# A change to a kernel

A Trainium2 kernel in raw Bass. Each change is traced through the code before it is run; then its result is given, and at the end why.

## The inputs

From the reference program:

~~~python
D_MODEL = 1024
BATCH = 1
SEQ = 512
DEPTH = 2
GRID_W = 64
Q_BLOCK = 128
ROPE_THETA = 10000.0
EPS = 1e-6
N_HEADS_A = 8
N_KV_A = 2
GROUP_A = N_HEADS_A // N_KV_A
HEAD_DIM_A = 64
WIDTH_A = N_HEADS_A * HEAD_DIM_A
N_HEADS_B = 8
Q_LORA = 384
KV_LORA = 256
QK_NOPE = 64
QK_ROPE = 32
V_DIM_B = 64
WIDTH_B = N_HEADS_B * V_DIM_B
IN_SIZES = (WIDTH_A, N_KV_A * HEAD_DIM_A, N_KV_A * HEAD_DIM_A, Q_LORA, KV_LORA, QK_ROPE, D_MODEL, D_MODEL)
IN_COLS = sum(IN_SIZES)
N_MOD = 6
N_EXPERTS = 16
N_GROUPS = 4
EXPERTS_PER_GROUP = N_EXPERTS // N_GROUPS
TOP_K = 2
D_EXPERT = 512
MOE_BLOCK = 128
kernel_name = "hybrid_gqa_mla_grouped_moe_encoder"
_drawn_inputs = setup_inputs
def setup_inputs(seed: int = 0) -> dict:
    key = jax.random.key(seed)
    ks = jax.random.split(key, 22)
    f32 = jnp.float32
    nrm = lambda k, shape, s: jax.random.normal(k, shape, f32) * s
    gain = lambda k, shape: 1.0 + 0.01 * jax.random.normal(k, shape, f32)
    return {
        "x": nrm(ks[0], (BATCH, SEQ, D_MODEL), 1.0),
        "c": nrm(ks[1], (BATCH, D_MODEL), 1.0),
        "w_ada": nrm(ks[2], (DEPTH, D_MODEL, N_MOD * D_MODEL), 0.5 * D_MODEL ** -0.5),
        "b_ada": nrm(ks[3], (DEPTH, N_MOD * D_MODEL), 0.01),
        "norm1": gain(ks[4], (DEPTH, D_MODEL)),
        "w_in": nrm(ks[5], (DEPTH, D_MODEL, IN_COLS), D_MODEL ** -0.5),
        "q_norm_a": gain(ks[6], (DEPTH, HEAD_DIM_A)),
        "k_norm_a": gain(ks[7], (DEPTH, HEAD_DIM_A)),
        "q_a_norm": gain(ks[8], (DEPTH, Q_LORA)),
        "kv_norm": gain(ks[9], (DEPTH, KV_LORA)),
        "w_q_b": nrm(ks[10], (DEPTH, Q_LORA, N_HEADS_B * (QK_NOPE + QK_ROPE)), Q_LORA ** -0.5),
        "w_kv_b": nrm(ks[11], (DEPTH, KV_LORA, N_HEADS_B * (QK_NOPE + V_DIM_B)), KV_LORA ** -0.5),
        "w_proj_a": nrm(ks[12], (DEPTH, WIDTH_A, D_MODEL), WIDTH_A ** -0.5),
        "w_proj_b": nrm(ks[13], (DEPTH, WIDTH_B, D_MODEL), WIDTH_B ** -0.5),
        "w_o": nrm(ks[14], (DEPTH, D_MODEL, D_MODEL), D_MODEL ** -0.5),
        "norm2": gain(ks[15], (DEPTH, D_MODEL)),
        "w_router": nrm(ks[16], (D_MODEL, N_EXPERTS), D_MODEL ** -0.5),
        "router_bias": nrm(ks[17], (N_EXPERTS,), 0.01),
        "w1": nrm(ks[18], (DEPTH, N_EXPERTS, D_MODEL, D_EXPERT), D_MODEL ** -0.5),
        "w3": nrm(ks[19], (DEPTH, N_EXPERTS, D_MODEL, D_EXPERT), D_MODEL ** -0.5),
        "w2": nrm(ks[20], (DEPTH, N_EXPERTS, D_EXPERT, D_MODEL), D_EXPERT ** -0.5),
        "norm_f": gain(ks[21], (D_MODEL,)),
    }
def setup_inputs(seed=0):
    import zlib
    import numpy as np
    out = dict(_drawn_inputs(seed))
    spreads = {}
    factors = {'norm1': 5.885,
     'q_norm_a': 8.0,
     'k_norm_a': 8.0,
     'q_a_norm': 8.0,
     'kv_norm': 8.0,
     'norm_f': 5.486}
    for name, (base, spread) in spreads.items():
        noise = np.random.default_rng([zlib.crc32(name.encode()), seed]).standard_normal(out[name].shape)
        drawn = base * np.exp(spread * noise) if base else spread * noise
        out[name] = __import__('jax').numpy.asarray(drawn.astype(out[name].dtype))
    for name, factor in factors.items():
        out[name] = (out[name] * factor).astype(out[name].dtype)
    return out
~~~

## The kernel

This version passes the check below. Parts that the changes do not touch are left out, as marked.

~~~python
from contextlib import ExitStack
import numpy as np
import concourse.bass as bass
from concourse import mybir
P = 128
D = 1024
SEQ = 512
NT = SEQ // P
NC = D // P
DEPTH = 2
NMOD = 6
GRID_W = 64
THETA = 10000.0
EPS = 1e-6
HD = 64
# ... lines 16 to 20 left out
Z_ITEMS = ((0, 512), (512, 256), (768, 384), (1152, 288))
Z_V, Z_QL, Z_KVL, Z_KR = 640, 768, 1152, 1408
E = 16
EG = 4
F = 512
# ... lines 26 to 52 stand in the diff
    c[:, C_UT:C_UT + P] = np.triu(np.ones((P, P), np.float32), 1)
    pos = np.arange(SEQ)
    row, col = (pos // GRID_W).astype(np.float32), (pos % GRID_W).astype(np.float32)
# ... lines 56 to 59 left out
        for at, f in ((cc, np.cos), (cs, np.sin)):
# ... lines 61 to 64 left out
    token = np.arange(NT)[None, :] * P + np.arange(P)[:, None]
    c[:, C_TK:C_TK + NT] = token
# ... lines 67 to 72 stand in the diff
    f32, i32 = mybir.dt.float32, mybir.dt.int32
    ALU = mybir.AluOpType
    ACT = mybir.ActivationFunctionType
    X = mybir.AxisListType.X
    b_ada_v = b_ada.rearrange("l (g q n) -> l g q n", q=4, n=512)
    mod_d = nc.dram_tensor("mod_d", [DEPTH, NMOD * D], f32, kind="Internal").ap()
    xn_d = nc.dram_tensor("xn_d", [SEQ, D], f32, kind="Internal").ap()
    ys_d = nc.dram_tensor("ys_d", [SEQ * 2, D], f32, kind="Internal").ap()
# ... lines 81 to 89 left out
    w1_v = w1.rearrange("l e (p c) f -> (l e) p c f", c=NC)
    w3_v = w3.rearrange("l e (p c) f -> (l e) p c f", c=NC)
    w2_v = w2.rearrange("l e (c p) n -> (l e) p c n", p=P)
    with ExitStack() as ctx:
        def sb(name, shape, dt=f32):
            return ctx.enter_context(nc.sbuf_tensor(name, shape, dt))
        def sem(name):
            return ctx.enter_context(nc.semaphore(name))
        ring = sb("ring", [P, R, 4096])
        x = sb("x", [P, NT, D])
        hT = sb("hT", [P, NC, SEQ])
        reg_a = sb("reg_a", [P, 4096])
# ... lines 102 to 105 left out
        reg_f = sb("reg_f", [P, 2048])
        cst = sb("cst", [P, C_N])
# ... lines 108 to 121 left out
        lsum = sb("lsum", [P, 4])
        linv = sb("linv", [P, 4])
# ... lines 124 to 135 stand in the diff
        sin_a = cst[:, C_SA:C_SA + 128].rearrange("p (t n) -> p t n", t=NT)
        cos_b = cst[:, C_CB:C_CB + 64].rearrange("p (t n) -> p t n", t=NT)
# ... lines 138 to 145 left out
        xg = reg_b[:, 0:2048].rearrange("p (b n) -> p b n", b=2)
        xsT = reg_b[:, 2048:4096].rearrange("p (b c n) -> p b c n", b=2, c=NC)
        u_s = reg_b[:, 4096:4608]
        sg_e = reg_b[:, 4608:5120]
        uT = reg_b[:, 5120:5632].rearrange("p (c n) -> p c n", c=4)
# ... lines 151 to 159 left out
        ysb = reg_d[:, 0:2048].rearrange("p (b n) -> p b n", b=2)
# ... lines 161 to 173 left out
        def rt(k):
            return reg_f[:, k * 64:(k + 1) * 64].rearrange("p (t e) -> p t e", t=NT)
# ... lines 176 to 184 stand in the diff
            return cur[:, 0, c:c + 1]
        def scale2(c):
            return cur[:, 3, c:c + 1]
# ... lines 188 to 193 stand in the diff
        def heads_kv(k):
            return ring[:, k % R, 3 * 384:3 * 384 + 2 * 512].rearrange("p (a n) -> p a n", a=2)
        bank = [ctx.enter_context(nc.psum_tensor(f"bank{k}", [P, 512], f32)) for k in range(8)]
# ... lines 197 to 218 left out
        cur2_s = sem("scale2_ready")
# ... lines 220 to 226 stand in the diff
        wm_s = sem("root_table_loaded")
# ... lines 228 to 230 left out
        tr_r = sem("transposes_ready")
# ... lines 232 to 258 left out
        xn_st = sem("normed_stored")
        lg_r = sem("logits_ready")
        sc_s = sem("router_scores")
        oh_s = sem("one_hots")
        rk_r = sem("ranks_ready")
# ... lines 264 to 271 stand in the diff
        u_s_s = sem("expert_hidden")
        y_r, y_e = sem("expert_out_ready"), sem("expert_out_read")
        ys_st = [sem(f"expert_out_stored{k}") for k in range(2)]
# ... lines 275 to 277 left out
        ov_sl = sem("extra_slots_of_tokens")
        ov_tp = sem("extra_table_psum_ready")
        ov_tb = sem("extra_table_ready")
# ... lines 281 to 295 left out
        def wait(eng, s, value):
            eng.wait_ge(s, value)
            eng.sem_inc(ticks, 1)
        def after(l):
# ... lines 300 to 307 stand in the diff
                    with eng.Fori(0, E) as e:
                        n = eng.value_load(cnt_i[0:1, bass.ds(e, 1)], min_val=0, max_val=SEQ)
# ... lines 310 to 313 left out
        def _(sp):
            sp.dma_start(cond[:, 0, :], c_in[0].rearrange("(p c) -> p c", c=NC)).then_inc(cond_in, 16)
            for r in range(ADA_PRE):
                sp.dma_start(slot(r, 2, AW), ada_v[0, 0][:, 2 * r:2 * r + 2, :]).then_inc(w_rdy[r], 16)
# ... lines 318 to 323 left out
            def load(k, dst_shape, src):
                a, n = dst_shape
                sp.dma_start(slot(k % R, a, n), src).then_inc(w_rdy[k % R], 16)
# ... lines 327 to 333 left out
            with sp.Fori(0, DEPTH) as l:
# ... lines 335 to 377 left out
                load(21, (4, 512), pb_v[l, :, :, 512:D])
# ... lines 379 to 433 stand in the diff
            for t in range(NT):
# ... lines 435 to 438 left out
        def _(pool):
            pool.dma_start(cst[:, :], consts).then_inc(c_in_s, 16)
# ... lines 441 to 450 left out
            with pool.Fori(0, DEPTH) as l:
# ... lines 452 to 458 left out
                for g in range(2):
                    if g == 0:
                        wait(pool, tr_r, l * TR + (TR_LAT + 5))
# ... lines 462 to 465 left out
                pool.dma_start(cur[:, 2:4, :], mod_d[l, 3 * D:5 * D].rearrange("(m p c) -> p m c", m=2, c=NC)).then_inc(cur2_ld, 16)
                wait(pool, o_e, l * UNITS + UNITS)
                pool.dma_start(g1_row, mod_d[l, 2 * D:3 * D].partition_broadcast(P)).then_inc(row_ld, 16)
                pool.dma_start(g2_row, mod_d[l, 5 * D:6 * D].partition_broadcast(P)).then_inc(row_ld, 16)
                pool.dma_start(nf_row, norm_f.partition_broadcast(P)).then_inc(row_ld, 16)
                for t in range(NT):
# ... lines 472 to 511 stand in the diff
                    pool.tensor_copy(idy[:, 0:1], table[:, bass.ds(e + E, 1)]).then_inc(ov_i, 1)
# ... lines 513 to 518 left out
                    wait(pool, ov_st, n * 16 + 16)
# ... lines 520 to 527 stand in the diff
        def _(act):
# ... lines 529 to 561 left out
            with act.Fori(0, DEPTH) as l:
# ... lines 563 to 666 left out
                act.wait_ge(lg_r, l + 1)
                A(reg_f[:, 0:64], bank[2][:, 0:64], ACT.Sigmoid).then_inc(sc_s, 1)
                def tokens_out(g, b, p0):
                    for k in range(2):
                        act.wait_ge(tr_r, g + (k + 1))
                        for c in range(4):
                            cc = 4 * k + c
# ... lines 674 to 681 stand in the diff
                    gu = g if last else g + 2
# ... lines 683 to 696 stand in the diff
                        for c in range(4):
# ... lines 698 to 701 left out
                    act.wait_ge(ov_h, n * 2 + 1)
# ... lines 703 to 709 stand in the diff
                act.wait_ge(x2, DEPTH * NT + t + 1)
# ... lines 711 to 713 left out
        def _(v):
            TT, TS, STT = v.tensor_tensor, v.tensor_scalar, v.scalar_tensor_tensor
# ... lines 716 to 723 left out
# ... lines 724 to 729 stand in the diff
            def mean_square(base, t):
                v.wait_ge(sq_s, base * NT + (t + 1))
                TS(ssq[:, t:t + 1], ssq[:, t:t + 1], 1.0 / D, EPS, ALU.mult, ALU.add).then_inc(ms_s, 1)
            def scaled(base, t):
# ... lines 734 to 736 left out
                return TS(xn[:, t, :], x[:, t, :], rstd[:, t:t + 1], None, ALU.mult).then_inc(xn_s, 1)
            def combine(layer, t):
# ... lines 739 to 741 left out
                STT(x[:, t, :], cy[t][:, 1, :], gw[:, 1, t:t + 1], x[:, t, :], ALU.mult, ALU.add).then_inc(x2, 1)
# ... lines 743 to 751 left out
            with v.Fori(0, DEPTH) as l:
# ... lines 753 to 934 left out
                with v.If(l < DEPTH - 1):
                    v.wait_ge(nb_s, l * 16 + 16)
# ... lines 937 to 966 stand in the diff
                    v.drain()
                    v.wait_ge(h3_r, at + 1)
# ... lines 969 to 990 stand in the diff
# ... lines 991 to 993 left out
                    for h in range(2):
                        v.wait_ge(ov_y, n * 2 + (h + 1))
                        cols = slice(h * 512, (h + 1) * 512)
# ... lines 997 to 1010 stand in the diff
                    combine(DEPTH - 1, t)
                if t:
# ... lines 1013 to 1017 left out
                    STT(xn[:, u, :], x[:, u, :], rstd[:, u:u + 1], nf_row, ALU.mult, ALU.mult).then_inc(out_s, 1)
        @block.tensor
        def _(pe):
# ... lines 1021 to 1045 left out
            with pe.Fori(0, DEPTH) as l:
# ... lines 1047 to 1213 left out
                logits(NT - 1).then_inc(lg_r, 1)
# ... lines 1215 to 1222 left out
                pe.wait_ge(oh_s, l + 1)
# ... lines 1224 to 1236 stand in the diff
                        pe.wait_ge(tr_e, g + (k - 1))
                        for c in range(4):
                            ins = pe.transpose(bank[(p0 + k) % 2][:, c * P:(c + 1) * P], xv[:, 4 * k + c, :], ident)
                        ins.then_inc(tr_r, 1)
                def up(tokens, w1s, w3s, s1, s3):
                    for s, bk, done in ((w1s, 4, s1), (w3s, 5, s3)):
# ... lines 1243 to 1245 left out
                        ins.then_inc(done, 1)
                def down(s, done):
                    w = slot(s, 4, D)
                    for n in range(2):
                        for c in range(4):
                            ins = pe.matmul(bank[6 + n][:, :], uT[:, c, :], w[:, c, n * 512:(n + 1) * 512],
                                            start=c == 0, stop=c == 3)
                        ins.then_inc(done, 1)
                def hidden_transposes(b):
# ... lines 1255 to 1309 stand in the diff
                    xv = xg[:, 0, :].rearrange("p (q c) -> p c q", c=NC)
# ... lines 1311 to 1315 left out
                    up(xsT[:, 0, :, :], 3, 4, ov_h, ov_h)
                    pe.wait_ge(ov_u, n + 1)
# ... lines 1318 to 1328 stand in the diff
    from concourse.bass_utils import run_bass_kernel_spmd
# ... lines 1330 to 1340 left out
~~~

## The check

Each version is built for the chip and then run in the instruction-level simulator with its race detector on. The run must end, and the outputs must be finite and agree with the reference within bounds. A version can fail by a data race, a semaphore race, a deadlock, NaN or inf, wrong values, a read of memory that it has not written, or a refusal by the build. The simulator fills memory that was never written with NaN and refuses most reads of bytes that still belong to an earlier tile.

## Change 1, to the kernel above

~~~diff
--- before.py
+++ after.py
@@ -26,27 +26,56 @@
 BIG = 3.0e38
 R = 6
 NONE = 2 * SEQ
-MIX_ITEMS = 24
-ITEMS = MIX_ITEMS + 3 * E
+ITEMS = 24
 LOADS = [2 if k in (8, 11, 16, 20) else 1 for k in range(ITEMS)]
 ADA_A, ADA_B = (4, 5, 6, 7), (9, 10, 12, 13)
 ADA_ITEM = ADA_A + ADA_B
 ADA_PRE = 4
 NX = 2 * D // P
 ADA_IN = 8
-TR = 90
+TR = 78
 UNITS = 32
+PASSES = 12
+EXPERT_RANK = (None, None, 9, 10, 0, 1, 2, 11, 12, 5, 6, 7, 8, 3, 4, 13)
+TILES = (((0, 0, 128),), ((1, 0, 128),), ((2, 0, 64), (3, 64, 64)), ((4, 0, 128),), ((5, 0, 128),), ((6, 0, 128),),
+         ((7, 0, 64), (8, 64, 64)), ((9, 0, 32), (9, 32, 32), (9, 64, 32), (10, 96, 32)), ((10, 0, 64), (11, 64, 64)),
+         ((11, 0, 32), (12, 32, 32), (12, 64, 32), (12, 96, 32)), ((13, 0, 128),),
+         ((14, 0, 32), (14, 32, 32), (14, 64, 32), (15, 96, 32)))
+RANKED = E - 2
+def rows_by_rank():
+    first, rows = [None] * RANKED, [0] * RANKED
+    for p, tiles in enumerate(TILES):
+        for j, at, n in tiles:
+            r = EXPERT_RANK[j]
+            if r is not None:
+                first[r] = p * P + at if first[r] is None else first[r]
+                rows[r] += n
+    return first, rows
+MOE_LOADS = ((0, 0, 0), (0, 1, 1), (1, 0, 2), (1, 1, 3), (0, 2, 4), (1, 2, 5),
+             (2, 0, 6), (3, 0, 7), (2, 1, 0), (3, 1, 1), (4, 0, 2), (4, 1, 3), (2, 2, 4), (3, 2, 6),
+             (5, 0, 7), (5, 1, 0), (4, 2, 1), (6, 0, 5), (6, 1, 2), (5, 2, 3),
+             (7, 0, 4), (8, 0, 6), (7, 1, 7), (8, 1, 0), (6, 2, 1),
+             (9, 0, 5), (10, 0, 2), (9, 1, 3), (10, 1, 4), (7, 2, 6), (8, 2, 0),
+             (11, 0, 7), (11, 1, 1), (9, 2, 5), (10, 2, 3), (12, 0, 0), (12, 1, 6), (11, 2, 2),
+             (13, 0, 4), (13, 1, 5), (12, 2, 7),
+             (14, 0, 0), (15, 0, 1), (14, 1, 6), (15, 1, 3), (13, 2, 4), (14, 2, 5), (15, 2, 7))
+MOE_SLOT = {(j, m): s for j, m, s in MOE_LOADS}
 TR_N1, TR_QK, TR_LAT, TR_N2, TR_X0 = 0, 8, 13, 34, 42
 TR_MLA = (18, 26)
 AW = 2048
 C_ID, C_UT, C_CA, C_SA, C_CB, C_SB, C_GW, C_EW, C_TK, C_RW, C_IO = 0, 128, 256, 384, 512, 576, 640, 644, 660, 664, 672
-C_N = 800
+C_TR, C_KE, C_P0, C_BC = 800, 816, 832, 848
+C_N = 876
 GQA_PAIRS = [(j, t) for j in range(4) for t in range(NT)]
 def slot_loads(k):
     return sum(LOADS[j] for j in range(k % R, k + 1, R))
 PRE = [1 if s < ADA_PRE else 0 for s in range(R)]
 def slot_total(s):
-    return sum(LOADS[s::R])
+    return (sum(LOADS[s::R]) if s < R else 0) + sum(1 for load in MOE_LOADS if load[2] == s)
+def moe_loads(j, m):
+    s = MOE_SLOT[j, m]
+    n = [load for load in MOE_LOADS if load[2] == s].index((j, m, s)) + 1
+    return n + (PRE[s] + sum(LOADS[s::R]) if s < R else 0)
 def constants():
     c = np.zeros((P, C_N), np.float32)
     c[:, C_ID:C_ID + P] = np.eye(P, dtype=np.float32)
@@ -67,6 +96,14 @@
     for k in range(2):
         c[:, C_RW + k * NT:C_RW + (k + 1) * NT] = 2 * token + k - NONE
     c[:, C_IO:C_IO + P] = np.arange(P)
+    for k in range(2):
+        c[:, C_TR + k * 8:C_TR + (k + 1) * 8:2] = token
+        c[:, C_TR + k * 8 + 1:C_TR + (k + 1) * 8:2] = 2 * token + k - NONE
+    c[:, C_KE:C_KE + E] = E - 1 - np.arange(E)
+    c[:, C_P0:C_P0 + PASSES + 1] = P * np.arange(PASSES + 1)
+    first, rows = rows_by_rank()
+    c[:, C_BC:C_BC + RANKED] = first
+    c[:, C_BC + RANKED:C_BC + 2 * RANKED] = rows
     return c
 def trunk(nc, x_in, c_in, w_ada, b_ada, norm1, w_in, q_norm_a, k_norm_a, q_a_norm, kv_norm, w_q_b,
           w_kv_b, w_proj_a, w_proj_b, w_o, norm2, w_router, router_bias, w1, w3, w2, norm_f, consts, out):
@@ -124,12 +161,14 @@
         cur = sb("cur", [P, 4, NC])
         gain1, gain2 = sb("gain1", [P, NC]), sb("gain2", [P, NC])
         flag_i = sb("flag_i", [1, 1], i32)
+        order_i = sb("order_i", [1, RANKED], i32)
+        lim = sb("lim", [P, 2, E])
         cond = sb("cond", [P, 2, NC])
         gw = sb("gw", [P, 2, NT])
         table = sb("table", [P, 2 * E], i32)
         cnt_i = sb("cnt_i", [P, E], i32)
-        idx = sb("idx", [P, 2], i32)
-        idy = sb("idy", [P, 2], i32)
+        idx = sb("idx", [P, 1], i32)
+        idy = sb("idy", [P, 1], i32)
         ident = cst[:, C_ID:C_ID + P]
         utri = cst[:, C_UT:C_UT + P]
         cos_a = cst[:, C_CA:C_CA + 128].rearrange("p (t n) -> p t n", t=NT)
@@ -176,9 +215,19 @@
         score, biased, oh1, oh2, r_a, r_b = (rt(k) for k in range(6))
         r_s = reg_f[:, 448:640]
         upto = r_s[:, 64:128].rearrange("p (t e) -> p t e", t=NT)
-        rank_k = reg_f[:, 736:744].rearrange("p (k t) -> p k t", k=2)
-        chosen = reg_f[:, 768:1024].rearrange("p (k t n) -> p k t n", k=2, t=NT)
+        oh12 = reg_f[:, 128:256].rearrange("p (k n) -> p k n", k=2)
+        oh_x = reg_f[:, 0:128].rearrange("p (k n) -> p k n", k=2)
+        row_k = reg_f[:, 744:752]
+        pass_k = reg_f[:, 752:760]
+        chosen = reg_f[:, 768:960].rearrange("p (q w n) -> p q w n", q=2 * NT, w=2)
+        chosen_x = reg_f[:, 768:1024].rearrange("p (k t n) -> p k t n", k=2, t=NT)
         slot_of = reg_f[:, 1024:2048].rearrange("p (q n) -> p q n", n=P)
+        def rr(k):
+            return reg_f[:, 1024 + k * 196:1024 + (k + 1) * 196].rearrange("p (e r) -> p e r", e=RANKED)
+        more, rank_oh, order_p = rr(0), rr(1), rr(2)
+        lim_p = reg_f[:, 1024 + 3 * 196:1024 + 5 * 196].rearrange("p (m e r) -> p m e r", m=2, e=RANKED)
+        beyond = reg_f[:, 1024:1024 + 8 * (PASSES + 1)].rearrange("p (q n) -> p q n", n=PASSES + 1)
+        in_pass = reg_f[:, 1152:1152 + 8 * PASSES].rearrange("p (q n) -> p q n", n=PASSES)
         def scale1(c):
             return cur[:, 1, c:c + 1]
         def shift1(c):
@@ -188,6 +237,10 @@
         def shift2(c):
             return cur[:, 2, c:c + 1]
         def slot(s, a, n):
+            if s == R:
+                return hT[:, :, :].rearrange("p c n -> p (c n)")[:, 0:a * n].rearrange("p (a n) -> p a n", a=a)
+            if s == R + 1:
+                return reg_a[:, 0:a * n].rearrange("p (a n) -> p a n", a=a)
             return ring[:, s, 0:a * n].rearrange("p (a n) -> p a n", a=a)
         def heads_q(k):
             return ring[:, k % R, 0:3 * 384].rearrange("p (a n) -> p a n", a=3)
@@ -220,7 +273,7 @@
         mod_st = sem("mod_stored")
         col_r = sem("mod_columns_ready")
         cur_s = sem("layer_mod_ready")
-        w_rdy = [sem(f"slot{k}_loaded") for k in range(R)]
+        w_rdy = [sem(f"slot{k}_loaded") for k in range(R + 2)]
         x2 = sem("x_after_moe")
         x1 = sem("x_after_mixer")
         sq_s = sem("square_sums")
@@ -264,8 +317,8 @@
         ds_s = sem("counts_and_slots")
         tp_r = sem("slot_table_psum_ready")
         tb_s = sem("slot_table_ready")
-        ix_s = sem("gather_index_ready")
-        iy_s = sem("scatter_index_ready")
+        ord_s = sem("expert_order_ready")
+        fl_s = sem("counts_beyond_rows_ready")
         xg_s = [sem(f"tokens_gathered{k}") for k in range(2)]
         h1_r, h3_r = sem("h1_ready"), sem("h3_ready")
         sge_s = sem("h1_sigmoid")
@@ -300,8 +353,8 @@
             return nc.s_assert_within(l + 1, 1, DEPTH - 1, skip_runtime_bounds_check_because="inside If(l < DEPTH - 1)")
         def extra_blocks(eng, blocks, tables, body, new_table=None):
             most = eng.value_load(flag_i[0:1, 0:1], min_val=0, max_val=SEQ)
-            with eng.If(most > P):
-                with eng.Fori(1, eng.snap((most + (P - 1)) >> 7)) as b:
+            with eng.If(most > 0):
+                with eng.Fori(0, eng.snap((most + (P - 1)) >> 7)) as b:
                     if new_table is not None:
                         new_table(eng.snap(blocks), eng.snap(tables))
                     eng.reg_add(tables, tables, 1)
@@ -379,55 +432,127 @@
                 for n, s in ((0, ya_r), (1, yb_r)):
                     wait(sp, s, l * 8 + 4)
                     load(22 + n, (NC, 512), wo_v[l, :, :, n * 512:(n + 1) * 512])
+                def load_w1(j, e):
+                    s = MOE_SLOT[j, 0]
+                    sp.dma_start(slot(s, NC, F), w1_v[l * E + e]).then_inc(w_rdy[s], 16)
+                def load_w3(j, e):
+                    s = MOE_SLOT[j, 1]
+                    sp.dma_start(slot(s, NC, F), w3_v[l * E + e]).then_inc(w_rdy[s], 16)
+                def load_w2(j, e):
+                    s = MOE_SLOT[j, 2]
+                    sp.dma_start(slot(s, 4, D), w2_v[l * E + e]).then_inc(w_rdy[s], 16)
                 wait(sp, ga_r, l * 8 + 8)
-                load(24, (NC, F), w1_v[l * E])
+                load_w1(0, 0)
                 wait(sp, gb_r, l * 8 + 8)
-                load(25, (NC, F), w3_v[l * E])
+                load_w3(0, 0)
                 wait(sp, ya_r, l * 8 + 8)
-                load(26, (NC, F), w1_v[l * E + 1])
+                load_w1(1, 1)
                 wait(sp, yb_r, l * 8 + 8)
-                load(27, (NC, F), w3_v[l * E + 1])
+                load_w3(1, 1)
                 wait(sp, wo_r, l * 8 + 8)
-                load(28, (4, D), w2_v[l * E])
-                load(29, (NC, F), w1_v[l * E + 2])
-                wait(sp, h1_r, l * E + 1)
-                load(30, (NC, F), w3_v[l * E + 2])
-                wait(sp, h3_r, l * E + 1)
-                load(31, (4, D), w2_v[l * E + 1])
-                with sp.Fori(0, 6) as i:
-                    e0 = l * E + 2 * i
-                    for r in range(2):
-                        k = 32 + 3 * r
-                        wait(sp, h1_r, e0 + (r + 2))
-                        load(k, (NC, F), w1_v[e0 + (r + 3)])
-                        wait(sp, h3_r, e0 + (r + 2))
-                        load(k + 1, (NC, F), w3_v[e0 + (r + 3)])
-                        wait(sp, y_r, (e0 + (r + 1)) * 2)
-                        load(k + 2, (4, D), w2_v[e0 + (r + 2)])
-                wait(sp, h1_r, l * E + 14)
-                load(68, (NC, F), w1_v[l * E + 15])
-                wait(sp, h3_r, l * E + 14)
-                load(69, (NC, F), w3_v[l * E + 15])
-                wait(sp, y_r, l * 2 * E + 26)
-                load(70, (4, D), w2_v[l * E + 14])
-                wait(sp, h1_r, l * E + 15)
-                load(71, (4, D), w2_v[l * E + 15])
-                wait(sp, h3_r, l * E + 15)
-                wait(sp, y_r, l * 2 * E + 28)
-                wait(sp, h1_r, l * E + 16)
+                load_w2(0, 0)
+                load_w2(1, 1)
+                wait(sp, ord_s, l + 1)
+                rank = [None if r is None else sp.value_load(order_i[0:1, r:r + 1], min_val=0, max_val=E - 1) for r in EXPERT_RANK]
+                wait(sp, lg_r, l + 1)
+                load_w1(2, rank[2])
+                wait(sp, xn_st, l * 64 + 64)
+                load_w1(3, rank[3])
+                wait(sp, h1_r, l * PASSES + 1)
+                load_w3(2, rank[2])
+                wait(sp, h3_r, l * PASSES + 1)
+                load_w3(3, rank[3])
+                wait(sp, h1_r, l * PASSES + 2)
+                load_w1(4, rank[4])
+                wait(sp, h3_r, l * PASSES + 2)
+                load_w3(4, rank[4])
+                wait(sp, y_r, (l * PASSES + 1) * 2)
+                load_w2(2, rank[2])
+                wait(sp, h1_r, l * PASSES + 3)
+                load_w2(3, rank[3])
+                wait(sp, h1_r, l * PASSES + 3)
+                load_w1(5, rank[5])
+                wait(sp, h3_r, l * PASSES + 3)
+                load_w3(5, rank[5])
+                wait(sp, h3_r, l * PASSES + 3)
+                load_w2(4, rank[4])
+                wait(sp, y_r, (l * PASSES + 2) * 2)
+                load_w1(6, rank[6])
+                wait(sp, h1_r, l * PASSES + 4)
+                load_w3(6, rank[6])
+                wait(sp, h3_r, l * PASSES + 4)
+                load_w2(5, rank[5])
+                wait(sp, y_r, (l * PASSES + 3) * 2)
+                load_w1(7, rank[7])
+                wait(sp, y_r, (l * PASSES + 3) * 2)
+                load_w1(8, rank[8])
+                wait(sp, h1_r, l * PASSES + 5)
+                load_w3(7, rank[7])
+                wait(sp, h3_r, l * PASSES + 5)
+                load_w3(8, rank[8])
+                wait(sp, y_r, (l * PASSES + 4) * 2)
+                load_w2(6, rank[6])
+                wait(sp, h1_r, l * PASSES + 6)
+                load_w1(9, rank[9])
+                wait(sp, h3_r, l * PASSES + 6)
+                load_w1(10, rank[10])
+                wait(sp, y_r, (l * PASSES + 5) * 2)
+                load_w3(9, rank[9])
+                wait(sp, h1_r, l * PASSES + 7)
+                load_w3(10, rank[10])
+                wait(sp, h1_r, l * PASSES + 7)
+                load_w2(7, rank[7])
+                wait(sp, h3_r, l * PASSES + 7)
+                load_w2(8, rank[8])
+                wait(sp, h3_r, l * PASSES + 7)
+                load_w1(11, rank[11])
+                wait(sp, y_r, (l * PASSES + 6) * 2)
+                load_w3(11, rank[11])
+                wait(sp, h1_r, l * PASSES + 8)
+                load_w2(9, rank[9])
+                wait(sp, h3_r, l * PASSES + 8)
+                load_w2(10, rank[10])
+                wait(sp, y_r, (l * PASSES + 7) * 2)
+                load_w1(12, rank[12])
+                wait(sp, y_r, (l * PASSES + 7) * 2)
+                load_w3(12, rank[12])
+                wait(sp, h1_r, l * PASSES + 9)
+                load_w2(11, rank[11])
+                wait(sp, h3_r, l * PASSES + 9)
+                load_w1(13, rank[13])
+                wait(sp, y_r, (l * PASSES + 8) * 2)
+                load_w3(13, rank[13])
+                wait(sp, h1_r, l * PASSES + 10)
+                load_w2(12, rank[12])
+                wait(sp, h1_r, l * PASSES + 10)
+                load_w1(14, rank[14])
+                wait(sp, h3_r, l * PASSES + 10)
+                load_w1(15, rank[15])
+                wait(sp, h3_r, l * PASSES + 10)
+                load_w3(14, rank[14])
+                wait(sp, y_r, (l * PASSES + 9) * 2)
+                load_w3(15, rank[15])
+                wait(sp, h1_r, l * PASSES + 11)
+                load_w2(13, rank[13])
+                wait(sp, h3_r, l * PASSES + 11)
+                load_w2(14, rank[14])
+                wait(sp, y_r, (l * PASSES + 10) * 2)
+                load_w2(15, rank[15])
+                wait(sp, h1_r, l * PASSES + PASSES)
+                wait(sp, y_r, (l * PASSES + 10) * 2)
                 with sp.If(l < DEPTH - 1):
                     for i in range(3):
                         load_z(after(l), i)
-                wait(sp, y_r, l * 2 * E + 2 * E)
+                wait(sp, y_r, (l * PASSES + PASSES) * 2)
                 def body(e, n):
                     wait(sp, ov_free, n + 1)
                     sp.dma_start(slot(3, NC, F), w1_v[l * E + e]).then_inc(ov_w, 16)
                     sp.dma_start(slot(4, NC, F), w3_v[l * E + e]).then_inc(ov_w, 16)
                     sp.dma_start(slot(5, 4, D), w2_v[l * E + e]).then_inc(ov_w, 16)
-                wait(sp, ds_s, l + 1)
+                wait(sp, fl_s, l + 1)
                 extra_blocks(sp, n_ov, n_tab, body)
                 for b in range(2):
-                    wait(sp, ys_st[b], l * 128 + 128)
+                    wait(sp, ys_st[b], l * 96 + 96)
                 wait(sp, ov_all, l + 1)
                 for t in range(NT):
                     sp.dma_start(cy[t].rearrange("p k n -> p (k n)"), ys_d.rearrange("(t p k) n -> t p (k n)", p=P, k=2)[t]).then_inc(cg_s[t], 16)
@@ -472,40 +597,25 @@
                     wait(pool, xn_s, l * 2 * NT + NT + t + 1)
                     pool.dma_start(xn_d[t * P:(t + 1) * P, :], xn[:, t, :]).then_inc(xn_st, 16)
                 wait(pool, xn_st, l * 64 + 64)
-                def gather(e, b, n_wait):
-                    if n_wait is not None:
-                        wait(pool, tr_r, n_wait)
-                    if isinstance(e, int):
-                        tokens = table[:, e:e + 1]
-                    else:
-                        tokens = idx[:, b:b + 1]
-                        pool.tensor_copy(tokens, table[:, bass.ds(e, 1)]).then_inc(ix_s, 1)
-                        wait(pool, ix_s, l * 12 + (e - 2))
-                    pool.indirect_dma_start(xg[:, b, :], None, xn_d, bass.IndirectOffsetOnAxis(tokens, 0),
+                def gather(p):
+                    b = p % 2
+                    if p >= 2:
+                        wait(pool, tr_r, l * TR + (TR_X0 + 2 if p == 2 else TR_X0 + 3 * (p - 2) + 1))
+                    pool.indirect_dma_start(xg[:, b, :], None, xn_d, bass.IndirectOffsetOnAxis(table[:, p:p + 1], 0),
                                             bounds_check=SEQ - 1, oob_is_err=False).then_inc(xg_s[b], 16)
-                def scatter(e, b):
-                    wait(pool, y_e, (l * E + e) * 2 + 2)
-                    if isinstance(e, int):
-                        rows = table[:, E + e:E + e + 1]
-                    else:
-                        rows = idy[:, b:b + 1]
-                        pool.tensor_copy(rows, table[:, bass.ds(e + E, 1)]).then_inc(iy_s, 1)
-                        wait(pool, iy_s, l * 12 + (e + 1))
-                    pool.indirect_dma_start(ys_d, bass.IndirectOffsetOnAxis(rows, 0), ysb[:, b, :], None,
+                def scatter(p):
+                    b = p % 2
+                    wait(pool, y_e, (l * PASSES + p) * 2 + 2)
+                    pool.indirect_dma_start(ys_d, bass.IndirectOffsetOnAxis(table[:, PASSES + p:PASSES + p + 1], 0), ysb[:, b, :], None,
                                             bounds_check=2 * SEQ - 1, oob_is_err=False).then_inc(ys_st[b], 16)
                 wait(pool, tb_s, l + 1)
                 wait(pool, x1, l * 8 + 8)
-                gather(0, 0, None)
-                gather(1, 1, None)
-                gather(2, 0, l * TR + (TR_X0 + 2))
-                with pool.Fori(0, 6) as i:
-                    for r in range(2):
-                        f = 2 * i + r
-                        gather(f + 3, (3 + r) % 2, l * TR + (TR_X0 + 4) + f * 3)
-                        scatter(f, r)
-                gather(15, 1, l * TR + (TR_X0 + 4 + 12 * 3))
-                for f in range(12, E):
-                    scatter(f, f % 2)
+                for p in range(3):
+                    gather(p)
+                for p in range(PASSES):
+                    if p + 3 < PASSES:
+                        gather(p + 3)
+                    scatter(p)
                 def body(e, n):
                     wait(pool, ov_free, n + 1)
                     pool.tensor_copy(idx[:, 0:1], table[:, bass.ds(e, 1)]).then_inc(ov_i, 1)
@@ -520,8 +630,9 @@
                     pool.sem_inc(ov_free, 1)
                 def new_table(n, m):
                     for b in range(2):
-                        wait(pool, ys_st[b], l * 128 + 128)
+                        wait(pool, ys_st[b], l * 96 + 96)
                     wait(pool, ov_tb, m + 1)
+                wait(pool, fl_s, l + 1)
                 extra_blocks(pool, n_ov, n_tab, body, new_table)
                 pool.sem_inc(ov_all, 1)
         @block.scalar
@@ -674,8 +785,8 @@
                             ins = A(xsT[:, b, cc, :], bank[(p0 + k) % 2][:, c * P:(c + 1) * P], ACT.Identity,
                                     scale=scale2(cc), bias=shift2(cc))
                         ins.then_inc(tr_e, 1)
-                def expert(e, p, g, first=False, last=False):
-                    act.wait_ge(h1_r, l * E + e + 1)
+                def expert(e, p, g, last=False):
+                    act.wait_ge(h1_r, l * PASSES + e + 1)
                     A(sg_e, bank[4][:, :], ACT.Sigmoid).then_inc(sge_s, 1)
                     if not last:
                         tokens_out(g, 1 - p, p)
@@ -683,14 +794,8 @@
                     act.wait_ge(tr_r, gu + 1)
                     A(uT[:, :, :], bank[(p if not last else 1)][:, :], ACT.Copy).then_inc(tr_e, 1)
                 tokens_out(l * TR + TR_X0, 0, 0)
-                expert(0, 0, l * TR + TR_X0 + 2, first=True)
-                for e in (1, 2):
-                    expert(e, e % 2, l * TR + (TR_X0 + 2 + 3 * e))
-                with act.Fori(0, 6) as i:
-                    for r in range(2):
-                        e = 2 * i + (3 + r)
-                        expert(e, (3 + r) % 2, l * TR + (TR_X0 + 2 + 9 + 3 * r) + i * 6)
-                expert(15, 1, l * TR + (TR_X0 + 2 + 45), last=True)
+                for e in range(PASSES):
+                    expert(e, e % 2, l * TR + (TR_X0 + 2 + 3 * e), last=e == PASSES - 1)
                 def body(e, n):
                     for k in range(2):
                         act.wait_ge(ov_t, n * 3 + (k + 1))
@@ -703,7 +808,7 @@
                     A(sg_e, bank[4][:, :], ACT.Sigmoid).then_inc(ov_g, 1)
                     act.wait_ge(ov_t, n * 3 + 3)
                     A(uT[:, :, :], bank[0][:, :], ACT.Copy).then_inc(ov_te, 1)
-                wait(act, ds_s, l + 1)
+                wait(act, fl_s, l + 1)
                 extra_blocks(act, n_ov, n_tab, body)
             warm_root(DEPTH + 1)
             for t in range(NT):
@@ -724,6 +829,8 @@
             v.wait_ge(x_in_s, 16 * NT)
             v.sem_inc(x2, NT)
             v.wait_ge(c_in_s, 16 * 5)
+            v.tensor_copy(lim[:, 0, 0:2], cst[:, C_P0:C_P0 + 2])
+            v.memset(lim[:, 1, 0:2], float(P))
             v.wait_ge(b_in, 16)
             v.wait_ge(ada_ps, ADA_PRE)
             TT(mod_q, bank[0][:, :], mod_q, ALU.add).then_inc(ada_ev, 1)
@@ -937,30 +1044,71 @@
                     v.wait_ge(nm_r, l + 1)
                     TT(mod_c[:, :, :].rearrange("p m c -> p (m c)"), bank[7][:, 0:2 * NC],
                        bias_c[:, :, :].rearrange("p m c -> p (m c)"), ALU.add)
-                for k, oh in ((0, oh1), (1, oh2)):
-                    TT(chosen[:, k, :, 0:E], oh, cst[:, C_TK:C_TK + NT].unsqueeze(2).broadcast_to([P, NT, E]), ALU.mult)
-                    TT(chosen[:, k, :, E:2 * E], oh,
-                       cst[:, C_RW + k * NT:C_RW + (k + 1) * NT].unsqueeze(2).broadcast_to([P, NT, E]), ALU.mult)
                 v.wait_ge(rk_r, l + 1)
                 rank = bank[3][:, 0:NT * E].rearrange("p (t e) -> p t e", t=NT)
-                TT(r_b, oh1, rank, ALU.mult)
-                TT(biased, oh2, rank, ALU.mult)
-                v.drain()
-                v.tensor_reduce(rank_k[:, 0, :], r_b, X, ALU.add)
-                v.tensor_reduce(rank_k[:, 1, :], biased, X, ALU.add)
-                v.tensor_copy(cnt_i[:, :], bank[3][:, NT * E:(NT + 1) * E])
-                v.tensor_reduce(r_s[0:1, 160:161], bank[3][0:1, NT * E:(NT + 1) * E], X, ALU.max)
-                v.drain()
-                v.tensor_copy(flag_i[:, :], r_s[0:1, 160:161])
-                def slots_of_tokens(done):
+                count = bank[3][:, NT * E:(NT + 1) * E]
+                key = r_s[:, 64:80]
+                STT(key, count, float(E), cst[:, C_KE:C_KE + E], ALU.mult, ALU.add)
+                v.drain()
+                TT(more, key[:, 2:E].unsqueeze(1).broadcast_to([P, RANKED, RANKED]),
+                   key[:, 2:E].unsqueeze(2).broadcast_to([P, RANKED, RANKED]), ALU.is_gt)
+                v.drain()
+                v.tensor_reduce(r_s[:, 80:80 + RANKED], more, X, ALU.add)
+                v.drain()
+                TT(rank_oh, r_s[:, 80:80 + RANKED].unsqueeze(2).broadcast_to([P, RANKED, RANKED]),
+                   cst[:, C_IO:C_IO + RANKED].unsqueeze(1).broadcast_to([P, RANKED, RANKED]), ALU.is_equal)
+                v.drain()
+                TT(order_p[0:1], rank_oh[0:1].rearrange("p e r -> p r e"),
+                   cst[0:1, C_IO + 2:C_IO + E].unsqueeze(1).broadcast_to([1, RANKED, RANKED]), ALU.mult)
+                for m in range(2):
+                    TT(lim_p[:, m], rank_oh,
+                       cst[:, C_BC + m * RANKED:C_BC + (m + 1) * RANKED].unsqueeze(1).broadcast_to([P, RANKED, RANKED]), ALU.mult)
+                v.drain()
+                v.tensor_reduce(r_s[0:1, 96:96 + RANKED], order_p[0:1], X, ALU.add)
+                v.tensor_reduce(lim[:, :, 2:E], lim_p, X, ALU.add)
+                v.drain()
+                v.tensor_copy(order_i[:, :], r_s[0:1, 96:96 + RANKED]).then_inc(ord_s, 1)
+                TT(r_b, rank, lim[:, 0:1, :].broadcast_to([P, NT, E]), ALU.add)
+                TT(biased, rank, lim[:, 1:2, :].broadcast_to([P, NT, E]), ALU.is_ge)
+                v.drain()
+                STT(r_b, biased, float(2 * P * PASSES), r_b, ALU.mult, ALU.add)
+                v.drain()
+                rb_k = reg_f[:, 320:384].unsqueeze(1).broadcast_to([P, 2, NT * E])
+                TT(oh_x, oh12, rb_k, ALU.mult)
+                v.drain()
+                v.tensor_reduce(row_k, reg_f[:, 0:128].rearrange("p (q e) -> p q e", e=E), X, ALU.add)
+                v.drain()
+                TT(beyond, row_k.unsqueeze(2).broadcast_to([P, 2 * NT, PASSES + 1]),
+                   cst[:, C_P0:C_P0 + PASSES + 1].unsqueeze(1).broadcast_to([P, 2 * NT, PASSES + 1]), ALU.is_ge)
+                v.drain()
+                v.tensor_reduce(pass_k, beyond[:, :, 1:PASSES + 1], X, ALU.add)
+                TT(in_pass, beyond[:, :, 0:PASSES], beyond[:, :, 1:PASSES + 1], ALU.subtract)
+                v.drain()
+                STT(pass_k, pass_k, -float(P), row_k, ALU.mult, ALU.add)
+                TT(chosen, in_pass.unsqueeze(2).broadcast_to([P, 2 * NT, 2, PASSES]),
+                   cst[:, C_TR:C_TR + 4 * NT].rearrange("p (q w) -> p q w", w=2).unsqueeze(3).broadcast_to([P, 2 * NT, 2, PASSES]), ALU.mult)
+                v.drain()
+                def slots_of_tokens(at, done):
                     TT(slot_of, cst[:, C_IO:C_IO + P].unsqueeze(1).broadcast_to([P, 2 * NT, P]),
-                       reg_f[:, 736:744].unsqueeze(2).broadcast_to([P, 2 * NT, P]), ALU.is_equal).then_inc(done, 1)
-                def take_table(done):
-                    v.tensor_copy(table[:, 0:E], bank[3][:, P:P + E])
-                    TS(table[:, E:2 * E], bank[3][:, P + E:P + 2 * E], float(NONE), None, ALU.add).then_inc(done, 1)
-                slots_of_tokens(ds_s)
+                       at.unsqueeze(2).broadcast_to([P, 2 * NT, P]), ALU.is_equal).then_inc(done, 1)
+                def take_table(n, done):
+                    v.tensor_copy(table[:, 0:n], bank[2][:, 0:n])
+                    TS(table[:, n:2 * n], bank[2][:, n:2 * n], float(NONE), None, ALU.add).then_inc(done, 1)
+                slots_of_tokens(pass_k, ds_s)
+                TT(r_b, rank, lim[:, 1:2, :].broadcast_to([P, NT, E]), ALU.subtract)
+                TT(key, count, lim[:, 1, :], ALU.subtract)
+                v.drain()
+                TT(oh_x, oh12, rb_k, ALU.mult)
+                TS(key, key, 0.0, None, ALU.max)
+                v.drain()
+                v.tensor_reduce(row_k, reg_f[:, 0:128].rearrange("p (q e) -> p q e", e=E), X, ALU.add)
+                v.tensor_copy(cnt_i[:, :], key)
+                v.tensor_reduce(r_s[0:1, 160:161], key[0:1, :], X, ALU.max)
+                v.drain()
+                TS(row_k, row_k, float(P), None, ALU.add)
+                v.tensor_copy(flag_i[:, :], r_s[0:1, 160:161]).then_inc(fl_s, 1)
                 v.wait_ge(tp_r, l + 1)
-                take_table(tb_s)
+                take_table(PASSES, tb_s)
                 def hidden(at):
                     v.wait_ge(sge_s, at + 1)
                     TT(u_s, bank[4][:, :], sg_e, ALU.mult)
@@ -969,22 +1117,16 @@
                     TT(u_s, bank[5][:, :], u_s, ALU.mult).then_inc(u_s_s, 1)
                 def put_out(f, p):
                     for n in range(2):
-                        v.wait_ge(y_r, (l * E + f) * 2 + (n + 1))
+                        v.wait_ge(y_r, (l * PASSES + f) * 2 + (n + 1))
                         cols = slice(n * 512, (n + 1) * 512)
                         TT(ysb[:, p, cols], bank[6 + n][:, :], g2_row[:, cols], ALU.mult).then_inc(y_e, 1)
-                for e in range(3):
-                    hidden(l * E + e)
-                    if e:
+                for e in range(PASSES + 1):
+                    if e < PASSES:
+                        hidden(l * PASSES + e)
+                    if e >= 1:
+                        if e >= 3:
+                            v.wait_ge(ys_st[(e - 1) % 2], l * 96 + 16 * ((e - 1) // 2))
                         put_out(e - 1, (e - 1) % 2)
-                with v.Fori(0, 6) as i:
-                    for r in range(2):
-                        hidden(l * E + 2 * i + (3 + r))
-                        v.wait_ge(ys_st[r], l * 128 + (i * 16 + 16))
-                        put_out(2 * i + (2 + r), r)
-                hidden(l * E + 15)
-                for f in (14, 15):
-                    v.wait_ge(ys_st[f % 2], l * 128 + 112)
-                    put_out(f, f % 2)
                 def body(e, n):
                     v.wait_ge(ov_g, n + 1)
                     TT(u_s, bank[4][:, :], sg_e, ALU.mult)
@@ -997,14 +1139,18 @@
                         TT(ysb[:, 0, cols], bank[6 + h][:, :], g2_row[:, cols], ALU.mult).then_inc(ov_ye, 1)
                 def new_table(n, m):
                     v.wait_ge(ov_free, n + 1)
-                    TS(rank_k, rank_k, -float(P), None, ALU.add)
+                    TS(row_k, row_k, -float(P), None, ALU.add)
+                    for k, oh in ((0, oh1), (1, oh2)):
+                        TT(chosen_x[:, k, :, 0:E], oh, cst[:, C_TK:C_TK + NT].unsqueeze(2).broadcast_to([P, NT, E]), ALU.mult)
+                        TT(chosen_x[:, k, :, E:2 * E], oh,
+                           cst[:, C_RW + k * NT:C_RW + (k + 1) * NT].unsqueeze(2).broadcast_to([P, NT, E]), ALU.mult)
                     v.drain()
-                    slots_of_tokens(ov_sl)
+                    slots_of_tokens(row_k, ov_sl)
                     v.wait_ge(ov_tp, m + 1)
-                    take_table(ov_tb)
-                v.wait_ge(ys_st[0], l * 128 + 128)
-                v.wait_ge(ys_st[1], l * 128 + 128)
-                wait(v, ds_s, l + 1)
+                    take_table(E, ov_tb)
+                v.wait_ge(ys_st[0], l * 96 + 96)
+                v.wait_ge(ys_st[1], l * 96 + 96)
+                wait(v, fl_s, l + 1)
                 extra_blocks(v, n_ov, n_tab, body, new_table)
             for t in range(NT + 1):
                 if t < NT:
@@ -1224,13 +1370,13 @@
                 pe.matmul(bank[3][:, 0:NT * E], utri, r_a, start=True, stop=False)
                 pe.matmul(bank[3][:, E:NT * E], ones[:, :], upto[:, 0:NT - 1, :], start=False, stop=True)
                 pe.matmul(bank[3][:, NT * E:(NT + 1) * E], ones[:, :], upto[:, NT - 1, :], start=True, stop=True).then_inc(rk_r, 1)
-                def slot_table(done):
+                def slot_table(n, per_token, done):
                     for q in range(2 * NT):
-                        ins = pe.matmul(bank[3][:, P:P + 2 * E], slot_of[:, q, :], chosen[:, q // NT, q % NT, :],
+                        ins = pe.matmul(bank[2][:, 0:2 * n], slot_of[:, q, :], per_token(q),
                                         start=q == 0, stop=q == 2 * NT - 1)
                     ins.then_inc(done, 1)
                 pe.wait_ge(ds_s, l + 1)
-                slot_table(tp_r)
+                slot_table(PASSES, lambda q: chosen[:, q, :, :].rearrange("p w n -> p (w n)"), tp_r)
                 def token_transposes(g, p0, b, first=False):
                     xv = xg[:, b, :].rearrange("p (q c) -> p c q", c=NC)
                     for k in range(2):
@@ -1255,55 +1401,53 @@
                     for c in range(4):
                         ins = pe.transpose(bank[b][:, c * P:(c + 1) * P], u_s[:, c * P:(c + 1) * P], ident)
                     return ins
-                def loaded(s, n):
-                    pe.wait_ge(w_rdy[s], l * (16 * slot_total(s)) + n * 16)
-                def nth(k):
-                    return PRE[k % R] + slot_loads(k)
-                def expert(e, p, g, slots, loads, gat, first=False, last=False):
-                    loaded(slots[0], loads[0])
+                def loaded(j, m):
+                    s = MOE_SLOT[j, m]
+                    pe.wait_ge(w_rdy[s], l * (16 * slot_total(s)) + 16 * moe_loads(j, m))
+                def places(p):
+                    return sorted({j for j, at, n in TILES[p]})
+                def up_tiles(p, m, bk, c):
+                    for j, at, n in TILES[p]:
+                        ins = pe.matmul(bank[bk][at:at + n, :], xsT[:, p % 2, c, at:at + n], slot(MOE_SLOT[j, m], NC, F)[:, c, :],
+                                        start=c == 0, stop=c == NC - 1)
+                    return ins
+                def down_tiles(p):
+                    for j in places(p):
+                        loaded(j, 2)
+                    for h in range(2):
+                        for c in range(4):
+                            for j, at, n in TILES[p]:
+                                ins = pe.matmul(bank[6 + h][at:at + n, :], uT[:, c, at:at + n],
+                                                slot(MOE_SLOT[j, 2], 4, D)[:, c, h * 512:(h + 1) * 512], start=c == 0, stop=c == 3)
+                        ins.then_inc(y_r, 1)
+                pe.wait_ge(xg_s[0], l * 96 + 16)
+                token_transposes(l * TR + TR_X0, 0, 0)
+                for p in range(PASSES):
+                    g = l * TR + (TR_X0 + 2 + 3 * p)
                     pe.wait_ge(tr_e, g - 1)
-                    for s, n, bk, done in ((slots[0], loads[0], 4, h1_r), (slots[1], loads[1], 5, h3_r)):
-                        loaded(s, n)
-                        wv = slot(s, NC, F)
+                    for m, done in ((0, h1_r), (1, h3_r)):
+                        for j in places(p):
+                            loaded(j, m)
                         for c in range(NC):
-                            if first and c == 4:
+                            if p == 0 and c == 4:
                                 pe.wait_ge(tr_e, g)
-                            ins = pe.matmul(bank[bk][:, :], xsT[:, p, c, :], wv[:, c, :], start=c == 0, stop=c == NC - 1)
+                            ins = up_tiles(p, m, 4 + m, c)
                         ins.then_inc(done, 1)
-                    if not last:
-                        pe.wait_ge(xg_s[1 - p], l * 128 + gat)
-                        token_transposes(g, p, 1 - p)
-                    if not first:
-                        loaded(slots[2], loads[2])
+                    if p + 1 < PASSES:
+                        pe.wait_ge(xg_s[(p + 1) % 2], l * 96 + 16 * ((p + 1) // 2 + 1))
+                        token_transposes(g, p % 2, (p + 1) % 2)
+                    if p >= 1:
                         pe.wait_ge(tr_e, g)
-                        if not (isinstance(e, int) and e == 1):
-                            pe.wait_ge(y_e, (l * E + e - 1) * 2)
-                        down(slots[2], y_r)
-                    pe.wait_ge(u_s_s, l * E + e + 1)
-                    gu = g if last else g + 2
+                        if p >= 2:
+                            pe.wait_ge(y_e, (l * PASSES + p - 1) * 2)
+                        down_tiles(p - 1)
+                    pe.wait_ge(u_s_s, l * PASSES + p + 1)
+                    gu = g + 2 if p + 1 < PASSES else g
                     pe.wait_ge(tr_e, gu - 1)
-                    hidden_transposes(1 if last else p).then_inc(tr_r, 1)
-                pe.wait_ge(xg_s[0], l * 128 + 16)
-                token_transposes(l * TR + TR_X0, 0, 0)
-                expert(0, 0, l * TR + (TR_X0 + 2), (0, 1), (nth(MIX_ITEMS), nth(MIX_ITEMS + 1)), 16, first=True)
-                def items(e):
-                    return [MIX_ITEMS + 2 + 3 * (e - 1) + q for q in range(3)]
-                for e in (1, 2):
-                    it = items(e)
-                    expert(e, e % 2, l * TR + (TR_X0 + 2 + 3 * e), [k % R for k in it], [nth(k) for k in it],
-                           16 * ((e + 1) // 2 + 1))
-                with pe.Fori(0, 6) as i:
-                    for r in range(2):
-                        it = items(3 + r)
-                        expert(2 * i + (3 + r), (3 + r) % 2, l * TR + (TR_X0 + 2 + 9 + 3 * r) + i * 6,
-                               [k % R for k in it], [i + nth(k) for k in it],
-                               i * 16 + 16 * ((4 + r) // 2 + 1))
-                it = items(15)
-                expert(15, 1, l * TR + (TR_X0 + 2 + 45), [k % R for k in it], [nth(k) for k in it], 0, last=True)
-                loaded((ITEMS - 1) % R, nth(ITEMS - 1))
+                    hidden_transposes(p % 2).then_inc(tr_r, 1)
                 pe.wait_ge(tr_e, l * TR + TR)
-                pe.wait_ge(y_e, (l * E + 15) * 2)
-                down((ITEMS - 1) % R, y_r)
+                pe.wait_ge(y_e, (l * PASSES + PASSES - 1) * 2)
+                down_tiles(PASSES - 1)
                 def body(e, n):
                     pe.wait_ge(ov_w, n * 48 + 48)
                     pe.wait_ge(ov_x, n * 16 + 16)
@@ -1318,11 +1462,11 @@
                     hidden_transposes(0).then_inc(ov_t, 1)
                     pe.wait_ge(ov_te, n * 3 + 3)
                     down(5, ov_y)
-                pe.wait_ge(y_e, l * 2 * E + 2 * E)
-                wait(pe, ds_s, l + 1)
+                pe.wait_ge(y_e, (l * PASSES + PASSES) * 2)
+                wait(pe, fl_s, l + 1)
                 def new_table(n, m):
                     pe.wait_ge(ov_sl, m + 1)
-                    slot_table(ov_tp)
+                    slot_table(E, lambda q: chosen_x[:, q // NT, q % NT, :], ov_tp)
                 extra_blocks(pe, n_ov, n_tab, body, new_table)
 def kernel(**inputs):
     import concourse.bacc as bacc
~~~

### Trace

1. The hunks, in order.
- Constants: `ITEMS` 24, `TR` 78, `PASSES` 12, `TILES`, `MOE_LOADS`, `cst` columns 800 to 876, `slot_total`, `moe_loads`.
- New `order_i` and `lim`; new `reg_f` views.
- Slot 6 is `hT` and slot 7 is `reg_a`; eight `w_rdy`; new `ord_s`, `fl_s`.
- `extra_blocks` starts at `b = 0` when `most > 0`.
- SP: 48 expert loads, 14 `value_load`s.
- Pool: 12 gathers and 12 scatters.
- ACT: 12 passes.
- DVE: ranking; table read from `bank[2]`; `put_out` waits.
- PE: table into `bank[2]`; matmuls into partition slices of banks 4 to 7.

2. Do the constants fit? `C_TR` takes 800:816, `C_KE` 816:832, `C_P0` 832:845, `C_BC` 848:876, which equals `C_N`. Places that span two passes need contiguous rows. Place 10 starts at 7·128+96 = 992 and has 32+64 rows, ending at 1088. Place 11 covers 1088 to 1184, place 12 ends at 1280, place 15 covers 1504 to 1536. `EXPERT_RANK` holds 0 to 13 once each. The last pass has g = 44+33 = 77 and one more increment, giving `TR` = 78.

3. Does a load overwrite a slot still being read? After pass p, `h1_r` and `h3_r` stand at p+1; after down p, `y_r` stands at 2(p+1). Each arrow carries the wait in front of the load (layer 0).
- Slot 0: (0,0) h1 1→(2,1) h3 3→(5,1) h3 5→(8,1) h3 7→(8,2) y14→(12,0) h1 10→(14,0).
- Slot 1: (0,1) h3 1→(3,1) h3 3→(4,2) y8→(6,2) y12→(11,1) h3 10→(15,0).
- Slot 2: (1,0) h1 2→(4,0) h1 4→(6,1) h3 6→(10,0) h1 9→(11,2). Place 10 is last used in pass 8, so 9 is right.
- Slot 3: (1,1) h3 2→(4,1) h3 4→(5,2) y10→(9,1) h3 8→(10,2) y18→(15,1).
- Slot 4: (0,2) y2→(2,2) y6→(7,0) h1 7→(10,1) h3 9→(13,0) h1 11→(13,2).
- Slot 5: (1,2) y4→(6,0) h1 6→(9,0) h1 8→(9,2) y16→(13,1) h3 11→(14,2).
- Slot 6: (2,0) h1 3→(3,2) y6→(8,0) h1 7→(7,2) y14→(12,1) h3 10→(14,1).
- Slot 7: (3,0) h1 3→(5,0) h1 5→(7,1) h3 7→(11,0) h1 10→(12,2) y20→(15,2).
Every wait names the last reader. `load_z` follows `h1_r` 12 and `y_r` 20, which release slots 0, 1 and 2. The body of `load_z` is left out.

4. Slots 6 and 7 at first use. `wait(sp, lg_r, l + 1)` follows the logits matmuls. `wait(sp, xn_st, l * 64 + 64)` follows the four stores of `xn`. The views of `reg_a` are left out. The last readers are (14,1) and (15,2), and the `cy` loads come after `y_r` 24 and `ys_st` 96.

5. Is there a cycle between SP and PE? Pass p runs up w1, up w3, transposes, then down p−1.
- Pass 2 needs (3,1), released by h3 1.
- Down 2, inside pass 3, needs (3,2), released by h1 3.
- Pass 7 needs (9,1) behind y10 from pass 5, and (10,1) behind h1 7.
- Pass 11 needs (15,1) behind y18 from pass 9.
- Down 11 needs (15,2) behind y20 from pass 10.
Each release comes from an earlier point of PE's stream. `moe_loads` adds `PRE[s] + sum(LOADS[s::R])`, the mixer's loads on that slot. A slot's next expert load is issued only after PE consumed the previous one, so a single DMA meets each wait.

6. Gathers and scatters. Token transposes of pass 0 end at `tr_r` 44, those of pass q ≥ 1 at 46+3(q−1). Gather p reuses the buffer of p−2: p=2 waits 44, p=3 waits 46, p=11 waits 42+27+1 = 70 = 46+24. Six gathers per buffer make 96. PE waits `16 * ((p + 1) // 2 + 1)`: 16 for pass 1, 32 for pass 2, 96 for pass 11. `put_out(2)` waits `ys_st[0]` 16; `put_out(11)` waits `ys_st[1]` 80, scatter 9. Gather p+2, needed in pass p+1, is issued before scatter p−1, so the wait of that scatter never blocks it. The removed `ix_s` and `iy_s` guarded index copies that are removed with them.

7. The DVE chain. `key` (`r_s` 64:80) overlaps `upto`, which PE read before `rk_r`. A `v.drain()` stands between each writer and reader: `key`, `more`, `rank_oh`, `lim_p`, `lim`, `r_b`, `oh_x`, `row_k`, `beyond`, `in_pass`, `pass_k`. `oh_x` (0:128) overwrites `biased` only after the drain behind its reader. `slot_of` overwrites `in_pass` after the drain behind `TT(chosen, ...)`. `lim[:, :, 0:2]` is written once before the loop, as (0,128) and (128,128). `oh1` and `oh2` (128:256) stay intact for `chosen_x`. `cnt_i` is drained before the copy that increments `fl_s`. `chosen` has three free dims, 8·2·12 = 192 = 768:960.

8. Values. `more[e, r] = key[r] > key[e]` sums to the rank, and `C_KE` breaks ties. A token beyond its rows gets +3072, so `in_pass` is zero and `pass_k` ≥ 1536 matches no slot. The second `row_k` is rank − rows + 128; the first `new_table` subtracts 128, so the first 128 excess tokens of each expert land on 0 to 127 and placed ones are negative. `cnt_i` holds the excess, which suits `b` from 0. The per-expert test at lines 310 to 313 is left out. Empty rows gather token 0 and scatter to `NONE`, beyond `bounds_check`.

9. PSUM. DVE still reads `bank[3]` after `ds_s`, while PE writes the table to `bank[2]`: two banks. `bank[2]` held logits read by the Sigmoid that increments `sc_s`; the DVE wait on it is left out, and `ds_s` comes after the routing that uses those scores. `take_table` reads behind `tp_r` or `ov_tp`. Each DVE instruction has one PSUM input. In `up_tiles`, up to four groups interleave in one bank with `start=c == 0`. The Trainium skill, "PSUM — Partial Sum Buffer", states that a first matmul clears bits only on the quadrants it writes, that groups in different quadrants are independent, and that column tiles may share a bank. Starts are 0, 32, 64, 96 with 32, 64 or 128 rows, so no quadrant is shared and all 128 partitions are written. The Trainium skill, "TensorE: Matmul & The Clock Gate", lists those four starts as valid column positions.

10. Bank reuse on PE. Banks 4 and 5 are free after `u_s_s` of the previous pass. Pass 1 waits `tr_e` 46, both halves of `xsT`; `tr_e` g guards `uT` before down. `y_e` 2(p−1) frees banks 6 and 7. The last pass writes bank 11 % 2 = 1, and ACT reads `bank[1]`.

11. Space and registers. SBUF grows by a few hundred bytes per partition. Fourteen loaded values stay live on SP; the Trainium skill does not say how many registers a sequencer has.

12. Weighing. The printed lines show no race, cycle or wrong index. The riskiest new accesses are the weight DMAs into `hT` and `reg_a`, closed by `wait(sp, lg_r, l + 1)` and `wait(sp, xn_st, l * 64 + 64)`, and the column-tiled groups, closed by quadrant-aligned `TILES`. What remains possible is a build refusal over registers or tiled fp32 matmuls, then a fault in the omitted overflow lines, which now run more often. The forecast is a pass.

Verdict before the run: it passes the check (chance of passing: 62 in 100).

### Result

The version passed the check. It also gave the right result on a Trainium2 chip.

## Why change 1 passed

A near version failed with a data race:

~~~text
PsumBankConflict: PSUM bank conflict (core 0): PE WRITE(bank3) and the earlier DVE READ(bank3) both use PSUM bank 3, partitions 0-31, and nothing orders them: the earlier instruction is DVE instruction #567 and engine PE is only synchronized with DVE instructions through #565.
Prior Instruction I-4513 : DVE TensorTensor out=[dt.float32@reg_f_set+512:[[2048, 128], [1, 16]]] in=[dt.float32@bank3_set+64:[[512, 128], [1, 16]], dt.float32@lim_set+16:[[32, 128], [1, 16]]] op=AluOpType.subtract 
[cut]
~~~

From that version to this one:

~~~diff
--- before.py
+++ after.py
@@ -1093,6 +1093,6 @@
                        at.unsqueeze(2).broadcast_to([P, 2 * NT, P]), ALU.is_equal).then_inc(done, 1)
                 def take_table(n, done):
-                    v.tensor_copy(table[:, 0:n], bank[3][:, P:P + n])
-                    TS(table[:, n:2 * n], bank[3][:, P + n:P + 2 * n], float(NONE), None, ALU.add).then_inc(done, 1)
+                    v.tensor_copy(table[:, 0:n], bank[2][:, 0:n])
+                    TS(table[:, n:2 * n], bank[2][:, n:2 * n], float(NONE), None, ALU.add).then_inc(done, 1)
                 slots_of_tokens(pass_k, ds_s)
                 TT(r_b, rank, lim[:, 1:2, :].broadcast_to([P, NT, E]), ALU.subtract)
@@ -1373,5 +1373,5 @@
                 def slot_table(n, per_token, done):
                     for q in range(2 * NT):
-                        ins = pe.matmul(bank[3][:, P:P + 2 * n], slot_of[:, q, :], per_token(q),
+                        ins = pe.matmul(bank[2][:, 0:2 * n], slot_of[:, q, :], per_token(q),
                                         start=q == 0, stop=q == 2 * NT - 1)
                     ins.then_inc(done, 1)
~~~

The slot table's PSUM bank was the weak place. After `slots_of_tokens(pass_k, ds_s)`, DVE reads `bank[3]` twice more, `rank` and then `count`, while PE waits only on `pe.wait_ge(ds_s, l + 1)` before `slot_table`. The line `pe.matmul(bank[2][:, 0:2 * n], ...)`, with `take_table` reading `bank[2]`, keeps the engines in different banks.

The near version wrote `bank[3][:, P:P + 2 * n]`. Its I-4513 writes `reg_f`+512 from `bank3`+64 and `lim`+16: that is `TT(key, count, lim[:, 1, :], ALU.subtract)`, DVE #567. PE was ordered only through #565, likely the instruction that increments `ds_s`. The PE write is likely the table matmul; the message is cut there. The columns are disjoint, 64:80 against 128:152. The deciding rule is in the Trainium skill, "PSUM — Partial Sum Buffer": two engines in one bank and quadrant collide even at different columns. The message agrees.

The kernel before the change also built its table in `bank[3]`. There, the printed DVE reads of ranks and counts all stood ahead of `slots_of_tokens(ds_s)`. The near version on a chip: not run.

The trace in hindsight. Step 9 decided it: "DVE still reads `bank[3]` after `ds_s`, while PE writes the table to `bank[2]`". Step 12 did not rank that access among the riskiest, though the near version broke there.

Left-out lines carried step 3 (`load_z`), step 4 (views of `reg_a`, readers of `hT`), step 8 (the per-expert test) and step 9 (the DVE wait on `sc_s` that frees `bank[2]`).

The result settles the build doubts: 14 live values on SP and column-tiled fp32 matmuls are accepted, and the chip run was right. Whether these inputs entered the overflow path is not shown.

To carry over. When a change adds DVE reads of a PSUM bank after the instruction that increments the semaphore PE waits on, list the banks that PE writes next. A different column range of the same bank and quadrant does not separate them; a different bank or a later increment does.
